# A change to a kernel

A Trainium2 kernel in Tile for eight cores. Each change is traced through the code before it is run; then its result is given, and at the end why.

## The inputs

From the reference program:

~~~python
D_MODEL = 2048
BATCH = 1
SEQ = 256
DEPTH = 1
CHUNK = 64
GLA_HEADS = 4
GLA_DK = D_MODEL // 2 // GLA_HEADS
GLA_DV = D_MODEL // GLA_HEADS
GLA_RANK = 16
GLA_TAU = 16.0
GMLP_BLOCK = 128
GMLP_GROUPS = 4
GMLP_DG = D_MODEL // GMLP_GROUPS
D_FF = ((8 * D_MODEL + 3 * 256 - 1) // (3 * 256)) * 256
PLE_DIM = 256
ALPHA = (2 * DEPTH) ** 0.25
BETA = (8 * DEPTH) ** -0.25
LN_EPS = 1e-5
SPLIT_SIZES = (
    GLA_HEADS * GLA_DK,
    GLA_HEADS * GLA_DK,
    GLA_HEADS * GLA_DV,
    GLA_HEADS * GLA_DV,
    GLA_HEADS * GLA_RANK,
    D_MODEL,
    D_MODEL,
    D_MODEL,
    D_MODEL,
)
D_IN = sum(SPLIT_SIZES)
kernel_name = "hybrid_gla_gmlp_deepnorm_block"
_first_inputs = setup_float32
_narrow_inputs = setup_float32
~~~

The reference program's inputs, by name, type and shape, before any split over the cores:

~~~text
x: bfloat16 [1, 256, 2048]
p: bfloat16 [1, 1, 256, 256]
ln0_g: bfloat16 [2048]
ln0_b: bfloat16 [2048]
w_in: bfloat16 [1, 2048, 14400]
b_in: bfloat16 [1, 14400]
w_f2: bfloat16 [1, 4, 16, 256]
b_f2: bfloat16 [1, 4, 256]
gla_norm_g: bfloat16 [1, 4, 512]
gmlp_ln_g: bfloat16 [1, 4, 512]
gmlp_ln_b: bfloat16 [1, 4, 512]
w_s: bfloat16 [1, 4, 128, 128]
b_s: bfloat16 [1, 4, 128]
w_o: bfloat16 [1, 2048, 2048]
ln1_g: bfloat16 [1, 2048]
ln1_b: bfloat16 [1, 2048]
w_gu: bfloat16 [1, 2048, 11264]
w_down: bfloat16 [1, 5632, 2048]
w_pg: bfloat16 [1, 2048, 2048]
b_pg: bfloat16 [1, 2048]
w_pu: bfloat16 [1, 256, 2048]
ln2_g: bfloat16 [1, 2048]
ln2_b: bfloat16 [1, 2048]
~~~

## The kernel

This version passes the check below. Parts that the changes do not touch are left out, as marked.

~~~python
import numpy as np
from concourse import mybir
import concourse.bass as bass
from concourse import replica_groups as rg
ALL = [list(range(8))]
BF = mybir.dt.bfloat16
F32 = mybir.dt.float32
I32 = mybir.dt.int32
AF = mybir.ActivationFunctionType
OP = mybir.AluOpType
PE_Q = mybir.EngineType.PE
ALPHA = 2.0 ** 0.25
EPS = 1e-5
C8 = ("core_a", "core_b", "hbm")
C4 = ("core_a", "core_b")
def input_shard_spec():
    return {
        "w_f2": (None, C4, None, "hbm"),
# ... lines 19 to 29 left out
    }
def _bf16(a):
    import ml_dtypes
    return np.asarray(a, dtype=ml_dtypes.bfloat16)
def kernel(tc, ins, outs):
# ... lines 35 to 51 stand in the diff
    def wdma(out_ap, in_ap, paced=True):
        i = nc.sync.dma_start(out=out_ap, in_=in_ap)
        if paced:
            if len(dmas) >= DEPTH:
                tc.add_manual_dep(i.ins, dmas[-DEPTH].ins.name,
# ... lines 57 to 60 left out
    def sdma(out_ap, in_ap):
        return wdma(out_ap, in_ap, paced=False)
    import contextlib
    with contextlib.ExitStack() as es:
        P = es.enter_context(tc.sbuf_pool(name="main", bufs=1))
        acc = es.enter_context(tc.psum_pool(name="acc", bufs=4))
        aux = es.enter_context(tc.psum_pool(name="aux", bufs=4))
        es.enter_context(tc.manual_schedule(engines={PE_Q}))
        def accT(shape, dt=F32, nm="acc"):
            return acc.tile(shape, dt, name=nm, tag="acc")
        def auxT(shape, dt=F32, nm="aux"):
# ... lines 72 to 91 stand in the diff
            kk = 16 // n_dma
            for q in range(n_dma):
                wdma(t[:, q * kk:(q + 1) * kk, c0:c0 + ncol],
                     w_in[q * kk * 128:(q + 1) * kk * 128, bass.ds(pid * step + base, ncol)]
                     .rearrange("(k p) n -> p k n", p=128))
        def wcols(nm, base, ncol, step, n_dma=4):
            t = sb([128, 16, ncol], BF, nm, "S" + nm)
            wload(t, 0, base, ncol, step, n_dma)
            return t
        wv = sb([128, 16, 272], BF, "wv", "Swv")
        brow = sb([128, 528], BF, "brow")
        V.memset(brow[:], 0.0)
        bs = sb([128, 128], BF, "bs")
        V.memset(bs[:], 0.0)
        wload(wv, 0, 2048, 256, 256)
# ... lines 107 to 119 stand in the diff
        sdma(vB[43:45, :], ins["gla_norm_g"][0, 0].rearrange("(k p) -> k p", p=128))
# ... lines 121 to 129 stand in the diff
        sdma(gzln[:, 1, :], ins["gmlp_ln_b"][0].broadcast_to([128, 256]))
        ws = sb([128, 128], BF, "ws")
        sdma(ws[:], ins["w_s"][0, 0])
        sdma(bs[0:1, :], ins["b_s"][0])
        wu = wcols("wu", 6208, 256, 256)
        wga = wcols("wga", 10304, 256, 256)
        wgb = wcols("wgb", 12352, 256, 256)
        wo = sb([128, 2, 2048], BF, "wo")
        for cb in range(2):
            for q in range(2):
                wdma(wo[:, cb, q * 1024:(q + 1) * 1024],
                     ins["w_o"][0, cb * 128:(cb + 1) * 128, q * 1024:(q + 1) * 1024])
        wpu = sb([128, 2, 256], BF, "wpu")
        sdma(wpu[:], ins["w_pu"][0].rearrange("(k p) n -> p k n", p=128))
        pin = sb([128, 2, 256], BF, "pin")
        sdma(pin[:], ins["p"][0, 0].rearrange("(b p) n -> p b n", p=128))
        g2r = sb([8, 2, 256], BF, "g2r")
        sdma(g2r[:, 0, :], ins["ln2_g"][0].rearrange("(k f) -> k f", f=256))
        sdma(g2r[:, 1, :], ins["ln2_b"][0].rearrange("(k f) -> k f", f=256))
        w_gu = ins["w_gu"][0]
        wgu = sb([128, 16, 1408], BF, "wgu")
        for c0, src, ncol, nd in ((0, 0, 256, 4), (768, 5632, 256, 4), (256, 256, 448, 8), (1024, 5632 + 256, 384, 8),
                                  (704, 5632 + 640, 64, 2)):
            kk = 16 // nd
            for q in range(nd):
                wdma(wgu[:, q * kk:(q + 1) * kk, c0:c0 + ncol],
                     w_gu[q * kk * 128:(q + 1) * kk * 128, bass.ds(pid * 704 + src, ncol)]
                     .rearrange("(k p) n -> p k n", p=128))
        wpg = sb([128, 16, 256], BF, "wpg", "Swz")
        for q in range(4):
            wdma(wpg[:, q * 4:(q + 1) * 4, :],
                 ins["w_pg"][0, q * 512:(q + 1) * 512, :].rearrange("(k p) n -> p k n", p=128))
        wd = [sb([128, 2, 2048], BF, "wd%d" % i, t) for i, t in enumerate(("Swv", "Swog", "Swu"))]
        V.memset(wd[2][64:128, 1, :], 0.0)
        for kt in range(6):
            n = 128 if kt < 5 else 64
            for q in range(2):
                wdma(wd[kt // 2][:n, kt % 2, q * 1024:(q + 1) * 1024],
                     ins["w_down"][0, kt * 128:kt * 128 + n, q * 1024:(q + 1) * 1024])
        def rsqrt16(nv, n, nm):
            y = sb([128, n], F32, nm + "_y")
            t = sb([128, n], F32, nm + "_t")
            V.tensor_scalar(y[:].bitcast(I32), nv.bitcast(I32), 1, None, op0=OP.arith_shift_right)
            V.tensor_scalar(y[:].bitcast(I32), y[:].bitcast(I32), -1.0, 1597463007.0 - 2.0 ** 30,
                            op0=OP.mult, op1=OP.add)
            for c in (3.0, 12.0):
                if n == 1:
                    V.tensor_scalar(t[:], y[:], y[:, 0:1], nv, op0=OP.mult, op1=OP.mult)
                else:
                    V.tensor_tensor(t[:], y[:], y[:], op=OP.mult)
                    V.tensor_tensor(t[:], t[:], nv, op=OP.mult)
                V.scalar_tensor_tensor(y[:], t[:], c, y[:], op0=OP.add, op1=OP.mult)
            return y
        def pair(dst, src, nm):
            with tc.collective(replica_groups=ALL, shared_outs=[dst], sems=1, alternate_barrier_sems=True,
                               stream=nm) as cc:
                (r,) = cc.sems
                for arm in tc.SwitchCoreId([mybir.EngineType.Pool], n=128):
                    pi = rg.get_cc_xor_peer_info(arm.logical, 1)
                    cc.remote_dma(dst, src, remote_sem=r, pid=pi.peer_pid, routing_id=pi.peer_routing_id,
                                  dma_engine_mask=pi.peer_dma_mask)
                    cc.wait_inc(r, bin(pi.peer_dma_mask).count("1"), acquire=[dst])
        def bcast(dst, src, stream=None, **kw):
            with tc.collective(replica_groups=ALL, shared_outs=[dst], sems=1, stream=stream) as cc:
# ... lines 194 to 199 stand in the diff
        V.memset(epsr[:, 0:1], 0.0)
        V.memset(epsr[:, 1:2], EPS)
        onesf = sb([128, 256], F32, "onesf")
        V.memset(onesf[:], 1.0)
        seg = [0, 128, 256, 512]
        KT = sb([128, 768], BF, "KT")
        V.memset(KT[:], 0.0)
# ... lines 207 to 209 left out
        warm_ps = auxT([128, 128], F32, "warm")
        def warm(n):
            for _ in range(n):
                T.matmul(warm_ps[:], lhsT=ones[:], rhs=ones[:], start=True, stop=True)
        vecA = sb([128, 32], F32, "vecA")
        pv = auxT([128, 32], BF, "pvA")
        T.transpose(pv[:, 0:32], vA[:], I_bf[0:32, 0:32])
        V.tensor_copy(vecA[:], pv[:])
        def gb(v0, v1):
            return [v.rearrange("p (n g) -> p g n", g=2).unsqueeze(2).broadcast_to([128, 2, 16, 8]) for v in (v0, v1)]
        def apply_ln(dst, n1, gv, bv):
            pT = auxT([128, 2, 128], BF, "pT")
            for g2 in range(2):
                T.transpose(pT[:, g2, :], n1[:, g2, :], I_bf)
# ... lines 224 to 267 stand in the diff
        def fg_t(b):
# ... lines 269 to 281 stand in the diff
        V.tensor_copy(vec[:], pv[:, 0:47])
        half_b = sb([128, 13], F32, "half_b")
        V.tensor_scalar(half_b[:], vec[:, 34:47], 0.5, None, op0=OP.mult)
        g4 = sb([128, 2], F32, "g4")
# ... lines 286 to 297 stand in the diff
        V.tensor_scalar(mn[:], fp[:], vec[:, 42:43], 0.0, op0=OP.add, op1=OP.min)
        A.activation(ab[:], ab[:], AF.Exp, scale=-1.0)
        A.activation(ab[:], ab[:], AF.Ln, bias=1.0)
        la = sb([128, 256], F32, "la")
        V.tensor_tensor(la[:], mn[:], ab[:], op=OP.subtract)
        B = sb([128, 256], F32, "Bc")
# ... lines 304 to 336 stand in the diff
                     start=True, stop=True)
# ... lines 338 to 394 stand in the diff
            V.tensor_scalar(zmv[:], zmv[:], 0.5, None, op0=OP.mult)
            V.tensor_tensor(zd[:], zst, zr, op=OP.subtract)
            zv = sb([128, 2], F32, "zv")
            V.scalar_tensor_tensor(zv[:], zd[:, 0::2], -0.25, zd[:, 0::2], op0=OP.mult, op1=OP.mult)
            V.scalar_tensor_tensor(zv[:], zv[:], -EPS, zmv[:, :, 1], op0=OP.add, op1=OP.subtract)
            zrs = rsqrt16(zv[:], 2, "zrs")
            V.tensor_scalar(zrs[:], zrs[:], 1.0 / 16.0, None, op0=OP.mult)
            for b in range(2):
                V.tensor_scalar(zn[:, b, :], gz[:, b, :], zmv[:, b, 0:1], zrs[:, b:b + 1],
# ... lines 404 to 409 stand in the diff
        gu = [sb([128, 2, 128], BF, "gu%d" % b) for b in range(2)]
        ta = [sb([128, 2, 128], BF, "ta%d" % b) for b in range(2)]
        tb = [sb([128, 2, 128], BF, "tb%d" % b) for b in range(2)]
        Pm = [sb([128, 2, 128], BF, "Pm%d" % b) for b in range(2)]
        yb = [sb([128, 2, 128], BF, "yb%d" % b) for b in range(2)]
        gps = {}
        def gate_mm(w, nm, b, cb):
            if cb == 0:
                gps[nm, b] = accT([128, 2, 128], F32, nm)
            featmm(gps[nm, b][:, cb, :], w, cb * 128, b)
            return gps[nm, b][:, cb, :]
        def u_part(b, cb):
            A.activation(gu[b][:, cb, :], gate_mm(wu, "up", b, cb), AF.Gelu, bias=vec[:, 36 + cb:37 + cb])
# ... lines 423 to 447 stand in the diff
            if use_v:
# ... lines 449 to 463 stand in the diff
        def red_sum(terms, nm):
            r = Red()
            r.nm = nm
            r.pr = auxT([128, 2, 128], F32, nm + "pr")
            for g2 in range(2):
                tt = terms(g2)
                for j, (l, rr) in enumerate(tt):
                    T.matmul(r.pr[:, g2, :], lhsT=l, rhs=rr, start=j == 0, stop=j == len(tt) - 1)
            m2 = sb([128, 2], F32, nm + "m2")
            junk = sb([128, 256], BF, nm + "j", "junk")
            prf = r.pr[:].rearrange("p a b -> p (a b)")
            A.activation(junk[:], prf, AF.Square, accum_out=m2[:, 1:2])
            V.reduce_sum(m2[:, 0:1], prf, axis=mybir.AxisListType.X)
            r.m2 = m2
            return r
        def red_stat(r):
# ... lines 480 to 488 stand in the diff
            V.tensor_scalar(n1[:], r.pr[:], me[:, 0:1], rs[:, 0:1], op0=OP.subtract, op1=OP.mult)
            return n1
        epsr256 = sb([128, 2], F32, "epsr256")
        V.memset(epsr256[:, 0:1], 0.0)
# ... lines 493 to 498 stand in the diff
            red[b] = red_sum(lambda g2: [(hO[b][:, g2::2], I_hi), (hO[b][:, g2::2], I_lo)] +
                             [(rv[b][:, R, g2::2], I_bf) for R in range(8)], "l1%d" % b)
        def ln1_stat(b):
            red[b].n1 = red_stat(red[b])
        def ln1_out(b):
            apply_ln(h1O[b][:], red[b].n1, gv1, bv1)
            bcast(h1T[b][:], h1O[b][:], stream="b%d" % b, repeat="R p f -> S p R f")
        pu = sb([128, 2, 256], BF, "pu")
        def ple_up():
            pT_ = auxT([128, 2, 256], BF, "ppT")
            for kb in range(2):
                for b in range(2):
                    T.transpose(pT_[:, kb, b * 128:(b + 1) * 128], pin[:, b, kb * 128:(kb + 1) * 128], I_bf)
            pTs = sb([128, 2, 256], BF, "pTs")
            V.tensor_copy(pTs[:], pT_[:])
            pup = auxT([128, 2, 256], F32, "pup")
            for cb in range(2):
                for kb in range(2):
                    T.matmul(pup[:, cb, :], lhsT=wpu[:, kb, cb * 128:(cb + 1) * 128], rhs=pTs[:, kb, :],
                             start=kb == 0, stop=kb == 1)
            V.tensor_scalar(pu[:], pup[:], 0.5, None, op0=OP.mult)
        G2 = sb([128, 2, 256], BF, "G2")
        def ln2_vecs():
            gp = auxT([128, 2, 256], F32, "gp")
            T.matmul(gp[:].rearrange("p a b -> p (a b)"), lhsT=R8, rhs=g2r[:].rearrange("p a b -> p (a b)"),
# ... lines 524 to 526 left out
        sd2 = [sb([128, 8, 288], BF, "sd2%d" % b, "sx%d" % b) for b in range(2)]
        rv2 = [sb([128, 8, 288], BF, "rv2%d" % b, "rx%d" % b) for b in range(2)]
        def gu_group(b, cg):
            ps = accT([128, 4, 128], F32, "gups")
            if cg < 2:
                cols = [c + (2 * cg + j) * 128 for c in (0, 768) for j in range(2)]
            else:
# ... lines 534 to 540 stand in the diff
                V.tensor_tensor(fT[b][:, 2 * cg:2 * cg + 2, :], sg[:], ps[:, 2:4, :], op=OP.mult)
            else:
                A.activation(sg[:, 0, :], ps[:, 0, :], AF.Silu)
                A.activation(sg[0:64, 1, :], ps[0:64, 2, :], AF.Silu)
                V.tensor_tensor(fT[b][:, 4, :], sg[:, 0, :], ps[:, 1, :], op=OP.mult)
                V.tensor_tensor(fT[b][0:64, 5, :], sg[0:64, 1, :], ps[64:128, 2, :], op=OP.mult)
        def pg_group(b):
# ... lines 548 to 554 stand in the diff
                A.activation(tg[:, cb, :], pg[:, cb, :], AF.Tanh, scale=0.5, bias=half_b[:, 11 + cb:12 + cb])
                V.scalar_tensor_tensor(sd2[b][:, :, 256 + cb:288:2],
                                       tg[:, cb, :].rearrange("p (s t) -> p s t", t=16), 1.0,
                                       pu[:, cb, b * 128:(b + 1) * 128].rearrange("p (s t) -> p s t", t=16),
                                       op0=OP.add, op1=OP.mult)
        def wd_group(b, g):
            ps = accT([128, 4, 128], F32, "wdps")
            for j in range(4):
                nb = g * 4 + j
                for kt in range(6):
                    T.matmul(ps[:, j, :], lhsT=wd[kt // 2][:, kt % 2, nb * 128:(nb + 1) * 128], rhs=fT[b][:, kt, :],
                             start=kt == 0, stop=kt == 5)
# ... lines 567 to 574 stand in the diff
            red[b + 2] = red_sum(lambda g2: [(h1O[b][:, g2::2], I_hi), (h1O[b][:, g2::2], I_lo)] +
                                 [(rv2[b][:, R, g2:256:2], I_bf) for R in range(8)] + [(plt[:, g2, :], I_bf)],
                                 "l2%d" % b)
        def ln2_out(b):
            n2 = red_stat(red[b + 2])
            y = sb([128, 256], BF, "y%d" % b)
# ... lines 581 to 637 stand in the diff
~~~

## The check

Each version is built for the chip and then run in the instruction-level simulator with its race detector on. The run must end, and the outputs must be finite and agree with the reference within bounds. A version can fail by a data race, a semaphore race, a deadlock, NaN or inf, wrong values, a read of memory that it has not written, or a refusal by the build. The simulator fills memory that was never written with NaN and refuses most reads of bytes that still belong to an earlier tile. Tile gives a tile its slot at its first write; tiles of one tag take their slots in the order in which the code first writes them, while other ready work may be reordered; a deadlock over slots is found when the kernel is built. The race detector takes semaphore waits and drains, with what follows from them, as order. Queue order serves between TensorE's matmuls and transposes, except in the row-tile case below; on another engine it does not order a compute instruction's write after an earlier compute instruction's read, whatever the distance. It also counts as data races, when nothing orders them, two engines on one PSUM bank and 32-partition quadrant, reads included; two matmuls from different row tiles of one tiling mode into one bank and quadrant; and two Pool instructions in which different Q7 cores both read or both write the same 16 partitions, the cores being counted from each operand's start partition. A wait on an engine's compute instruction covers its earlier compute instructions. Most reads of SBUF or PSUM bytes last written under another tensor's name are refused, padding included.

## Change 1, to the kernel above

~~~diff
--- before.py
+++ after.py
@@ -35,17 +35,16 @@
     nc = tc.nc
     out = outs[0]
     V, A, G, T = nc.vector, nc.scalar, nc.gpsimd, nc.tensor
-    pid = nc.sync.partition_id()
-    pid_v = nc.vector.partition_id()
     eye = np.eye(128, dtype=np.float32)
     ahi = float(_bf16(ALPHA).astype(np.float32))
     alo = float(_bf16(ALPHA - ahi).astype(np.float32))
     ii = np.arange(128)
     msk = ((ii[:, None] // 64) >= (ii[None, :] // 64)).astype(np.float32)
-    sel8 = (ii[:, None] // 8 == ii[None, :] // 8).astype(np.float32) / 8.0
+    sel8 = (ii[:, None] // 8 == ii[None, :] // 8).astype(np.float32) / 2048.0
     r8 = np.zeros((128, 128), np.float32)
     r8[:8] = (np.arange(8)[:, None] == (ii[None, :] % 8))
-    cbf_d = nc.inline_tensor(_bf16(np.concatenate([eye, ahi * eye, alo * eye, msk, r8], axis=1)), name="cbf")
+    eye_d = nc.inline_tensor(_bf16(eye), name="eye")
+    cbf_d = nc.inline_tensor(_bf16(np.concatenate([ahi * eye, alo * eye, msk, r8], axis=1)), name="cbf")
     cf_d = nc.inline_tensor(np.concatenate([sel8, eye], axis=1).astype(np.float32), name="cf32")
     dmas = []
     DEPTH = 4
@@ -72,20 +71,25 @@
             return aux.tile(shape, dt, name=nm, tag="aux")
         def sb(shape, dt, nm, tag=None):
             return P.tile(shape, dt, name=nm, tag=tag or nm)
-        xs = sb([128, 2, 256], BF, "xs")
-        for b in range(2):
-            nc.sync.dma_start(out=xs[:, b, :], in_=ins["x"][0, bass.ds(pid * 16 + b * 128, 16), :]
-                              .rearrange("t (n f) -> (t n) f", f=256))
-        cf = sb([128, 256], F32, "cf_s")
-        nc.scalar.dma_start(out=cf[:], in_=cf_d[:, :])
-        cbf = sb([128, 640], BF, "cbf_s")
-        nc.scalar.dma_start(out=cbf[:], in_=cbf_d[:, :])
-        I_bf, I_hi, I_lo, MSK = (cbf[:, i * 128:(i + 1) * 128] for i in range(4))
-        R8 = cbf[0:8, 512:640]
-        SEL, EYEF = cf[:, 0:128], cf[:, 128:256]
+        xh = [sb([128, 2048], BF, "xh%d" % b, "sx%d" % b) for b in range(2)]
+        for q in range(4):
+            nc.sync.dma_start(out=xh[0][:, q * 512:(q + 1) * 512], in_=ins["x"][0, 0:128, q * 512:(q + 1) * 512])
+        for q in range(2):
+            nc.sync.dma_start(out=xh[1][:, q * 1024:(q + 1) * 1024],
+                              in_=ins["x"][0, 128:256, q * 1024:(q + 1) * 1024])
+        I_t = sb([128, 128], BF, "eye_s")
+        nc.scalar.dma_start(out=I_t[:], in_=eye_d[:, :])
+        I_bf = I_t[:]
         vA = sb([32, 128], BF, "vA")
         nc.scalar.dma_start(out=vA[0:16, :], in_=ins["ln0_g"].rearrange("(k p) -> k p", p=128))
         nc.scalar.dma_start(out=vA[16:32, :], in_=ins["ln0_b"].rearrange("(k p) -> k p", p=128))
+        pid = nc.sync.partition_id()
+        pid_v = nc.vector.partition_id()
+        cf = sb([128, 256], F32, "cf_s")
+        cbf = sb([128, 512], BF, "cbf_s")
+        I_hi, I_lo, MSK = (cbf[:, i * 128:(i + 1) * 128] for i in range(3))
+        R8 = cbf[0:8, 384:512]
+        SEL, EYEF = cf[:, 0:128], cf[:, 128:256]
         w_in = ins["w_in"][0]
         b_in = ins["b_in"]
         def wload(t, c0, base, ncol, step, n_dma=4):
@@ -107,13 +111,14 @@
         wdma(wv[:, :, 256:272], w_in[:, bass.ds((pid // 2) * 16 + 6144, 16)].rearrange("(k p) n -> p k n", p=128))
         sdma(brow[0:1, 0:256], b_in[:, bass.ds(pid * 256 + 2048, 256)])
         sdma(brow[0:1, 256:272], b_in[:, bass.ds((pid // 2) * 16 + 6144, 16)])
-        wk = wcols("wk", 1024, 128, 128, 2)
+        wf2 = sb([16, 128], BF, "wf2")
+        sdma(wf2[:], ins["w_f2"][0, 0])
+        sdma(brow[0:1, 272:528], b_in[:, bass.ds(pid * 256 + 8256, 256)])
+        wz = wcols("wz", 8256, 256, 256)
         vB = sb([47, 128], BF, "vB")
         sdma(vB[32:33, :], b_in[:, bass.ds(pid * 128, 128)])
         sdma(vB[33:34, :], b_in[:, bass.ds(pid * 128 + 1024, 128)])
         sdma(vB[42:43, :], ins["b_f2"][0])
-        wf2 = sb([16, 128], BF, "wf2")
-        sdma(wf2[:], ins["w_f2"][0, 0])
         for i, base in enumerate((4096, 6208, 10304, 12352)):
             sdma(vB[34 + 2 * i:36 + 2 * i, :],
                  b_in[0, bass.ds(pid * 256 + base, 256)].rearrange("(k p) -> k p", p=128))
@@ -121,9 +126,10 @@
         sdma(vB[45:47, :], ins["b_pg"][0].rearrange("(k p) -> k p", p=128))
         sdma(vB[0:16, :], ins["ln1_g"][0].rearrange("(k p) -> k p", p=128))
         sdma(vB[16:32, :], ins["ln1_b"][0].rearrange("(k p) -> k p", p=128))
+        wk = wcols("wk", 1024, 128, 128, 2)
+        sdma(cbf[:], cbf_d[:, :])
         wq = wcols("wq", 0, 128, 128, 2)
-        sdma(brow[0:1, 272:528], b_in[:, bass.ds(pid * 256 + 8256, 256)])
-        wz = wcols("wz", 8256, 256, 256)
+        sdma(cf[:], cf_d[:, :])
         gzln = sb([128, 2, 256], BF, "gzln")
         wog = wcols("wog", 4096, 256, 256)
         sdma(gzln[:, 0, :], ins["gmlp_ln_g"][0].broadcast_to([128, 256]))
@@ -194,6 +200,20 @@
                 (r,) = cc.sems
                 inc = cc.remote_dma_broadcast_einops(dst, src, remote_sem=r, **kw)
                 cc.wait_inc(r, inc, acquire=[dst])
+        def to_rank0(dst, src, stream):
+            with tc.collective(replica_groups=ALL, shared_outs=[dst[:]], sems=1, stream=stream) as cc:
+                (s,) = cc.sems
+                for arm in tc.SwitchCoreId([mybir.EngineType.Pool], n=128):
+                    r = arm.logical % 8
+                    if r:
+                        pi = rg.get_cc_xor_peer_info(arm.logical, r)
+                        cc.remote_dma(dst[:, r, :], src[:], remote_sem=s, pid=pi.peer_pid,
+                                      routing_id=pi.peer_routing_id, dma_engine_mask=pi.peer_dma_mask)
+                    else:
+                        n = sum(bin(rg.get_cc_xor_peer_info(arm.logical + q, q).peer_dma_mask).count("1")
+                                for q in range(1, 8))
+                        cc.wait_entry_barrier(synchronizes=[dst[:]])
+                        cc.wait_inc(s, n, acquire=[dst[:]])
         ones = sb([128, 128], BF, "ones")
         V.memset(ones[:], 1.0)
         epsr = sb([128, 2], F32, "epsr")
@@ -224,44 +244,43 @@
             o = dst.rearrange("p (t n g) -> p g t n", g=2, n=8)
             V.tensor_tensor(o, pT[:].rearrange("p g (t n) -> p g t n", n=8), gv, op=OP.mult)
             V.tensor_tensor(o, o, bv, op=OP.add)
-        hO = [sb([128, 256], BF, "hO%d" % b) for b in range(2)]
-        hT = [sb([128, 8, 256], BF, "hT%d" % b) for b in range(2)]
-        m0 = sb([128, 2, 2], F32, "m0")
-        for b in range(2):
-            s6 = sb([128, 6], F32, "ln0s%d" % b)
-            V.bn_stats(s6[:], xs[:, b, :])
-            V.bn_aggr(m0[:, b, :], s6[:])
-        m0q = sb([128, 2], F32, "m0q")
-        V.tensor_tensor(m0q[:], m0[:, :, 0], m0[:, :, 0], op=OP.mult)
-        V.tensor_tensor(m0[:, :, 1], m0[:, :, 1], m0q[:], op=OP.add)
-        p20 = auxT([128, 4], F32, "p20")
-        T.matmul(p20[:], lhsT=SEL, rhs=m0[:].rearrange("p a b -> p (a b)"), start=True, stop=True)
-        me0 = sb([128, 2, 2], F32, "me0")
-        V.tensor_copy(me0[:].rearrange("p a b -> p (a b)"), p20[:])
-        nv0 = sb([128, 2], F32, "nv0")
-        V.tensor_tensor(nv0[:], me0[:, :, 0], me0[:, :, 0], op=OP.mult)
-        V.tensor_tensor(nv0[:], me0[:, :, 1], nv0[:], op=OP.subtract)
-        rs0 = sb([128, 2], F32, "rs0")
-        A.activation(rs0[:], nv0[:], AF.Ln, bias=epsr[:, 1:2])
-        A.activation(rs0[:], rs0[:], AF.Exp, scale=-0.5)
-        gv0, bv0 = gb(vecA[:, 0:16], vecA[:, 16:32])
-        for b in range(2):
-            n0 = sb([128, 2, 128], BF, "n0%d" % b)
-            V.tensor_scalar(n0[:], xs[:, b, :].rearrange("p (g f) -> p g f", g=2), me0[:, b, 0:1], rs0[:, b:b + 1],
-                            op0=OP.subtract, op1=OP.mult)
-            apply_ln(hO[b][:], n0, gv0, bv0)
-            bcast(hT[b][:], hO[b][:], stream="g%d" % b, repeat="R p f -> S p R f")
+        hT = [sb([128, 16, 128], BF, "hT%d" % b) for b in range(2)]
+        n0 = [sb([128, 2048], BF, "n0%d" % b, "rx%d" % b) for b in range(2)]
+        m0 = [sb([128, 2], F32, "m0%d" % b) for b in range(2)]
+        rs0 = [sb([128, 1], F32, "rs0%d" % b) for b in range(2)]
+        ACT_K = (2, 5, 8, 11, 14)
+        def ln0_stats(b):
+            s6 = sb([128, 4, 6], F32, "ln0s%d" % b)
+            for q in range(4):
+                V.bn_stats(s6[:, q, :], xh[b][:, q * 512:(q + 1) * 512])
+            V.bn_aggr(m0[b][:], s6[:].rearrange("p a b -> p (a b)"))
+            A.activation(rs0[b][:], m0[b][:, 1:2], AF.Ln, bias=epsr[:, 1:2])
+            A.activation(rs0[b][:], rs0[b][:], AF.Exp, scale=-0.5)
+        def ln0_chunk(b, q):
+            c = slice(q * 512, (q + 1) * 512)
+            V.tensor_scalar(n0[b][:, c], xh[b][:, c], m0[b][:, 0:1], rs0[b][:, 0:1], op0=OP.subtract, op1=OP.mult)
+            pT = auxT([128, 4, 128], BF, "pT")
+            for j in range(4):
+                k = 4 * q + j
+                T.transpose(pT[:, j, :], n0[b][:, k * 128:(k + 1) * 128], I_bf)
+                if k in ACT_K:
+                    A.activation(hT[b][:, k, :], pT[:, j, :], AF.Identity, scale=vecA[:, k:k + 1],
+                                 bias=vecA[:, 16 + k:17 + k])
+                else:
+                    V.tensor_scalar(hT[b][:, k, :], pT[:, j, :], vecA[:, k:k + 1], vecA[:, 16 + k:17 + k],
+                                    op0=OP.mult, op1=OP.add)
+        warm(30)
+        ln0_stats(0)
         def hk(t, k):
-            return t[:].rearrange("p r f -> p (r f)")[:, k::16]
-        warm(60)
+            return t[:, k, :]
         def featmm(ps, w, c0, b):
             for k in range(16):
                 T.matmul(ps, lhsT=w[:, k, c0:c0 + 128], rhs=hk(hT[b], k), start=k == 0, stop=k == 15)
-        def tokmm(ps, w, b0, b):
-            n = w.shape[2]
-            T.matmul(ps, lhsT=ones[:], rhs=brow[:, b0:b0 + n], start=True, stop=False)
+        def tokmm(ps, w, b0, b, c0=0, n=None):
+            n = n or w.shape[2]
             for k in range(16):
-                T.matmul(ps, lhsT=hk(hT[b], k), rhs=w[:, k, :], start=False, stop=k == 15)
+                T.matmul(ps, lhsT=hk(hT[b], k), rhs=w[:, k, c0:c0 + n], start=k == 0, stop=False)
+            T.matmul(ps, lhsT=ones[:], rhs=brow[:, b0:b0 + n], start=False, stop=True)
         vv = sb([128, 2, 256], BF, "vv")
         fgT = sb([16, 256], BF, "fgT")
         fg = [sb([128, 16], BF, "fg%d" % b) for b in range(2)]
@@ -269,13 +288,29 @@
             pf = auxT([16, 128], BF, "pf")
             T.transpose(pf[:], fg[b][:], I_bf)
             V.tensor_copy(fgT[:, b * 128:(b + 1) * 128], pf[:])
+        vp0 = accT([128, 256], F32, "vp")
+        ln0_chunk(0, 0)
+        for q in range(4):
+            if q < 3:
+                ln0_chunk(0, q + 1)
+            for k in range(4 * q, 4 * q + 4):
+                T.matmul(vp0[:], lhsT=hk(hT[0], k), rhs=wv[:, k, 0:256], start=k == 0, stop=False)
+        T.matmul(vp0[:], lhsT=ones[:], rhs=brow[:, 0:256], start=False, stop=True)
+        A.copy(vv[:, 0, :], vp0[:])
+        ln0_stats(1)
+        for q in range(4):
+            ln0_chunk(1, q)
+        vp1 = accT([128, 256], F32, "vp")
+        tokmm(vp1[:], wv, 0, 1, 0, 256)
+        A.copy(vv[:, 1, :], vp1[:])
         for b in range(2):
-            vp = accT([128, 272], F32, "vp")
-            tokmm(vp[:], wv, 0, b)
-            V.tensor_copy(fg[b][:], vp[:, 256:272])
-            A.copy(vv[:, b, :], vp[:, 0:256])
-            if b == 1:
-                fg_t(0)
+            fq = auxT([128, 16], F32, "fq")
+            tokmm(fq[:], wv, 256, b, 256, 16)
+            V.tensor_copy(fg[b][:], fq[:])
+        hO = [sb([128, 256], BF, "hO%d" % b) for b in range(2)]
+        for b in range(2):
+            V.tensor_copy(hO[b][:].rearrange("p (t k) -> p t k", k=16),
+                          hT[b][:, :, bass.ds(pid_v * 16, 16)].rearrange("p k t -> p t k"))
         vec = sb([128, 47], F32, "vec")
         pv = auxT([128, 47], BF, "pvB")
         T.transpose(pv[:, 0:47], vB[:], I_bf[0:47, 0:47])
@@ -286,12 +321,27 @@
         V.tensor_scalar(g4[:], vec[:, 43:45], 0.25, None, op0=OP.mult)
         vg1 = sb([128, 16], F32, "vg1")
         V.tensor_scalar(vg1[:], vec[:, 0:16], 1.0 / 16.0, None, op0=OP.mult)
-        kp = accT([128, 2, 128], F32, "kp")
-        featmm(kp[:, 0, :], wk, 0, 0)
+        gz = sb([128, 2, 256], BF, "gz")
+        send1 = sb([128, 196], I32, "send1")
+        recv1 = sb([128, 196], I32, "recv1")
+        send2 = sb([128, 2], F32, "send2")
+        recv2 = sb([128, 2], F32, "recv2")
+        sA, rA = send1[:, 0:192].bitcast(BF), recv1[:, 0:192].bitcast(BF)
+        zst, zr = send1[:, 192:196].bitcast(F32), recv1[:, 192:196].bitcast(F32)
+        zps = {}
+        def z_mm(b):
+            zps[b] = accT([128, 256], F32, "zp")
+            tokmm(zps[b][:], wz, 272, b)
+        def z_post(b):
+            A.activation(gz[:, b, :], zps[b][:], AF.Gelu)
+            zs6 = sb([128, 6], F32, "zs6%d" % b)
+            V.bn_stats(zs6[:], gz[:, b, :])
+            V.bn_aggr(zst[:, 2 * b:2 * b + 2], zs6[:])
+        fg_t(0)
         fg_t(1)
+        z_mm(0)
         fp = auxT([128, 256], F32, "fp")
         T.matmul(fp[:], lhsT=wf2[:], rhs=fgT[:], start=True, stop=True)
-        featmm(kp[:, 1, :], wk, 0, 1)
         ab = sb([128, 256], F32, "ab")
         mn = sb([128, 256], F32, "mn")
         A.activation(ab[:], fp[:], AF.Abs, bias=vec[:, 42:43])
@@ -304,33 +354,40 @@
         V.tensor_tensor_scan(B[:], onesf[:], la[:], 0.0, op0=OP.mult, op1=OP.add)
         Cn = sb([128, 4], F32, "Cn")
         V.tensor_scalar(Cn[:], B[:, 63::64], 1.0 / 16.0, None, op0=OP.mult)
+        z_mm(1)
+        kp = accT([128, 2, 128], F32, "kp")
+        for b in range(2):
+            featmm(kp[:, b, :], wk, 0, b)
+        E = sb([128, 768], BF, "E")
+        for n in range(4):
+            w = 64 * (n + 1)
+            A.activation(E[:, seg[n]:seg[n] + w], B[:, 0:w], AF.Exp, scale=-1.0 / 16.0, bias=Cn[:, n:n + 1])
         kT = sb([128, 256], BF, "kT")
         V.tensor_scalar(kT[:], kp[:].rearrange("p a b -> p (a b)"), vec[:, 33:34], None, op0=OP.add)
+        for n in range(4):
+            w = 64 * (n + 1)
+            V.tensor_tensor(KT[:, seg[n]:seg[n] + w], E[:, seg[n]:seg[n] + w], kT[:, 0:w], op=OP.mult)
         qp = accT([128, 2, 128], F32, "qp")
         for b in range(2):
             featmm(qp[:, b, :], wq, 0, b)
         qT = sb([128, 256], BF, "qT")
         V.tensor_scalar(qT[:], qp[:].rearrange("p a b -> p (a b)"), vec[:, 32:33], 1.0 / 16.0,
                         op0=OP.add, op1=OP.mult)
-        E = sb([128, 768], BF, "E")
-        for n in range(4):
-            w = 64 * (n + 1)
-            A.activation(E[:, seg[n]:seg[n] + w], B[:, 0:w], AF.Exp, scale=-1.0 / 16.0, bias=Cn[:, n:n + 1])
-            V.tensor_tensor(KT[:, seg[n]:seg[n] + w], E[:, seg[n]:seg[n] + w], kT[:, 0:w], op=OP.mult)
-        gz = sb([128, 2, 256], BF, "gz")
-        send1 = sb([128, 384], BF, "send1")
-        recv1 = sb([128, 384], BF, "recv1")
-        send2 = sb([128, 6], F32, "send2")
-        recv2 = sb([128, 6], F32, "recv2")
-        zst, zr = send2[:, 2:6], recv2[:, 2:6]
-        def z_block(b):
-            zp = accT([128, 256], F32, "zp")
-            tokmm(zp[:], wz, 272, b)
-            A.activation(gz[:, b, :], zp[:], AF.Gelu)
-            zs6 = sb([128, 6], F32, "zs6%d" % b)
-            V.bn_stats(zs6[:], gz[:, b, :])
-            V.bn_aggr(zst[:, 2 * b:2 * b + 2], zs6[:])
-        z_block(0)
+        z_post(0)
+        z_post(1)
+        sil = [sb([128, 2, 128], BF, "sil%d" % b) for b in range(2)]
+        to = [sb([128, 2, 128], BF, "to%d" % b) for b in range(2)]
+        ogb = [sb([128, 2, 128], BF, "ogb%d" % b) for b in range(2)]
+        ogp = {}
+        def og_part(b, cb):
+            if cb == 0:
+                ogp[b] = accT([128, 2, 128], F32, "ogp")
+            featmm(ogp[b][:, cb, :], wog, cb * 128, b)
+            A.activation(to[b][:, cb, :], ogp[b][:, cb, :], AF.Tanh, scale=0.5, bias=half_b[:, cb:cb + 1])
+            V.tensor_scalar(ogb[b][:, cb, :], ogp[b][:, cb, :], vec[:, 34 + cb:35 + cb], None, op0=OP.add)
+            if cb == 1:
+                V.scalar_tensor_tensor(sil[b][:], to[b][:], 1.0, ogb[b][:], op0=OP.add, op1=OP.mult)
+        og_part(0, 0)
         ap_ = auxT([128, 384], F32, "ap")
         for n in range(4):
             T.matmul(ap_[:, n * 64:(n + 1) * 64], lhsT=KT[:, seg[n]:seg[n] + 128], rhs=qT[:, n * 64:(n + 1) * 64],
@@ -338,57 +395,32 @@
         for n in (2, 3):
             T.matmul(ap_[:, 128 + n * 64:192 + n * 64], lhsT=KT[:, seg[n] + 128:seg[n] + 256],
                      rhs=qT[:, n * 64:(n + 1) * 64], start=True, stop=True)
-        V.tensor_copy(send1[:], ap_[:])
+        V.tensor_copy(sA, ap_[:])
         pair(recv1[:], send1[:], "x1")
-        z_block(1)
         wsm = sb([128, 128], BF, "wsm")
         V.tensor_tensor(wsm[:], ws[:], MSK, op=OP.mult)
-        pw = auxT([128, 128], BF, "pw")
-        T.transpose(pw[:], wsm[:], I_bf)
         wsT = sb([128, 128], BF, "wsT")
-        V.tensor_copy(wsT[:], pw[:])
-        sil = [sb([128, 2, 128], BF, "sil%d" % b) for b in range(2)]
-        def og_half(b):
-            ogp = accT([128, 2, 128], F32, "ogp")
-            for cb in range(2):
-                featmm(ogp[:, cb, :], wog, cb * 128, b)
-            to = sb([128, 2, 128], BF, "to%d" % b)
-            ogb = sb([128, 2, 128], BF, "ogb%d" % b)
-            for cb in range(2):
-                A.activation(to[:, cb, :], ogp[:, cb, :], AF.Tanh, scale=0.5, bias=half_b[:, cb:cb + 1])
-                V.tensor_scalar(ogb[:, cb, :], ogp[:, cb, :], vec[:, 34 + cb:35 + cb], None, op0=OP.add)
-            V.scalar_tensor_tensor(sil[b][:], to[:], 1.0, ogb[:], op0=OP.add, op1=OP.mult)
-        og_half(0)
+        def ws_t():
+            pw = auxT([128, 128], BF, "pw")
+            T.transpose(pw[:], wsm[:], I_bf)
+            V.tensor_copy(wsT[:], pw[:])
         Ab = sb([128, 384], BF, "Ab")
-        V.tensor_tensor(Ab[:], send1[:], recv1[:], op=OP.add)
-        op_ = auxT([128, 2, 256], F32, "op")
-        for cb in range(2):
-            T.matmul(op_[:, cb, :], lhsT=vv[:, 0, cb * 128:(cb + 1) * 128], rhs=Ab[:, 0:256], start=True, stop=False)
-            T.matmul(op_[:, cb, 128:256], lhsT=vv[:, 1, cb * 128:(cb + 1) * 128], rhs=Ab[:, 256:384],
-                     start=False, stop=True)
         osq = sb([128, 2, 256], BF, "osq")
-        A.activation(osq[:], op_[:], AF.Square)
         og_ = sb([128, 2, 256], BF, "og_")
-        for cb in range(2):
-            V.tensor_scalar(og_[:, cb, :], op_[:, cb, :], g4[:, cb:cb + 1], None, op0=OP.mult)
-        def o_stats():
-            ssp = auxT([128, 2], F32, "ssp")
-            for b in range(2):
-                for cb in range(2):
-                    T.matmul(ssp[:, b:b + 1], lhsT=osq[:, cb, b * 128:(b + 1) * 128], rhs=ones[:, 0:1],
-                             start=cb == 0, stop=cb == 1)
-            V.tensor_copy(send2[:, 0:2], ssp[:])
-            pair(recv2[:], send2[:], "x2")
         zn = sb([128, 2, 256], BF, "zn")
         orb = sb([128, 2, 128], F32, "orb")
-        def after_x2():
-            ov = sb([128, 2], F32, "ov")
-            V.tensor_tensor(ov[:], send2[:, 0:2], recv2[:, 0:2], op=OP.add)
-            V.tensor_scalar(ov[:], ov[:], -1.0 / 512.0, -EPS, op0=OP.mult, op1=OP.add)
-            ors_ = rsqrt16(ov[:], 2, "ors")
-            for bb in range(2):
-                V.tensor_scalar(orb[:, bb, :], onesf[:, 0:128], ors_[:, bb:bb + 1], 1.0 / 16.0,
-                                op0=OP.mult, op1=OP.mult)
+        def o_mm():
+            V.tensor_tensor(Ab[:], sA, rA, op=OP.add)
+            op_ = auxT([128, 2, 256], F32, "op")
+            for cb in range(2):
+                T.matmul(op_[:, cb, :], lhsT=vv[:, 0, cb * 128:(cb + 1) * 128], rhs=Ab[:, 0:256], start=True,
+                         stop=False)
+                T.matmul(op_[:, cb, 128:256], lhsT=vv[:, 1, cb * 128:(cb + 1) * 128], rhs=Ab[:, 256:384],
+                         start=False, stop=True)
+            A.activation(osq[:], op_[:], AF.Square)
+            for cb in range(2):
+                V.tensor_scalar(og_[:, cb, :], op_[:, cb, :], g4[:, cb:cb + 1], None, op0=OP.mult)
+        def z_norm():
             zmv = sb([128, 2, 2], F32, "zmv")
             zd = sb([128, 4], F32, "zd")
             V.tensor_tensor(zmv[:].rearrange("p a b -> p (a b)"), zst, zr, op=OP.add)
@@ -404,6 +436,20 @@
                                 op0=OP.subtract, op1=OP.mult)
                 V.tensor_tensor(zn[:, b, :], zn[:, b, :], gzln[:, 0, :], op=OP.mult)
                 V.tensor_tensor(zn[:, b, :], zn[:, b, :], gzln[:, 1, :], op=OP.add)
+        def o_stats():
+            ssp = auxT([128, 2], F32, "ssp")
+            for b in range(2):
+                for cb in range(2):
+                    T.matmul(ssp[:, b:b + 1], lhsT=osq[:, cb, b * 128:(b + 1) * 128], rhs=ones[:, 0:1],
+                             start=cb == 0, stop=cb == 1)
+            V.tensor_scalar(send2[:], ssp[:], -1.0 / 512.0, -EPS / 2.0, op0=OP.mult, op1=OP.add)
+            pair(recv2[:], send2[:], "x2")
+            ov = sb([128, 2], F32, "ov")
+            V.tensor_tensor(ov[:], send2[:], recv2[:], op=OP.add)
+            ors_ = rsqrt16(ov[:], 2, "ors")
+            for bb in range(2):
+                V.tensor_scalar(orb[:, bb, :], onesf[:, 0:128], ors_[:, bb:bb + 1], 1.0 / 16.0,
+                                op0=OP.mult, op1=OP.mult)
         mT = [sb([128, 2, 128], BF, "mT%d" % b) for b in range(2)]
         sd = [sb([128, 8, 256], BF, "sd%d" % b, "sx%d" % b) for b in range(2)]
         rv = [sb([128, 8, 256], BF, "rv%d" % b, "rx%d" % b) for b in range(2)]
@@ -423,25 +469,26 @@
         def ga_part(b, cb):
             A.activation(ta[b][:, cb, :], gate_mm(wga, "gap", b, cb), AF.Tanh, scale=0.5,
                          bias=half_b[:, 4 + cb:5 + cb])
-        def gate_pre(b):
-            rbp = auxT([128, 128], F32, "rbp")
-            T.matmul(rbp[:], lhsT=orb[:, b, :], rhs=EYEF, start=True, stop=True)
+        def spatial(b):
             sgp = auxT([128, 2, 128], F32, "sgp")
             for cb in range(2):
                 T.matmul(sgp[:, cb, :], lhsT=ones[:], rhs=bs[:], start=True, stop=False)
                 T.matmul(sgp[:, cb, :], lhsT=zn[:, b, cb * 128:(cb + 1) * 128], rhs=wsT[:], start=False, stop=True)
-            ya = sb([128, 2, 128], BF, "ya%d" % b)
-            V.tensor_tensor(ya[:], og_[:, :, b * 128:(b + 1) * 128], sil[b][:], op=OP.mult)
-            V.tensor_tensor(ya[:], ya[:], rbp[:].unsqueeze(1).broadcast_to([128, 2, 128]), op=OP.mult)
-            V.scalar_tensor_tensor(Pm[b][:], ta[b][:], 1.0, ya[:], op0=OP.add, op1=OP.mult)
             V.scalar_tensor_tensor(yb[b][:], gu[b][:], 0.5, sgp[:], op0=OP.mult, op1=OP.mult)
+        def gla_pre(b):
+            V.tensor_tensor(Pm[b][:], og_[:, :, b * 128:(b + 1) * 128], sil[b][:], op=OP.mult)
+            V.scalar_tensor_tensor(Pm[b][:], ta[b][:], 1.0, Pm[b][:], op0=OP.add, op1=OP.mult)
+        def gla_rs(b):
+            rbp = auxT([128, 128], F32, "rbp")
+            T.matmul(rbp[:], lhsT=orb[:, b, :], rhs=EYEF, start=True, stop=True)
+            V.tensor_tensor(Pm[b][:], Pm[b][:], rbp[:].unsqueeze(1).broadcast_to([128, 2, 128]), op=OP.mult)
         def gb_part(b, cb):
             A.activation(tb[b][:, cb, :], gate_mm(wgb, "gbp", b, cb), AF.Tanh, scale=0.5,
                          bias=half_b[:, 6 + cb:7 + cb])
-        def m_part(b, cb):
-            Q = sb([128, 128], BF, "Q%d%d" % (b, cb))
-            V.scalar_tensor_tensor(Q[:], tb[b][:, cb, :], 1.0, yb[b][:, cb, :], op0=OP.add, op1=OP.mult)
-            V.tensor_tensor(mT[b][:, cb, :], Pm[b][:, cb, :], Q[:], op=OP.add)
+        def m_q(b, cb):
+            V.scalar_tensor_tensor(yb[b][:, cb, :], tb[b][:, cb, :], 1.0, yb[b][:, cb, :], op0=OP.add, op1=OP.mult)
+        def m_add(b):
+            V.tensor_tensor(mT[b][:], Pm[b][:], yb[b][:], op=OP.add)
         def evict_send(dst, ps, g, use_v):
             o = dst[:, :, 0:256].rearrange("p s (t k) -> p s t k", k=16)[:, :, :, 4 * g:4 * g + 4]
             i = ps[:].rearrange("p k (s t) -> p s t k", t=16)
@@ -449,15 +496,15 @@
                 V.tensor_copy(o, i)
             else:
                 A.copy(o, i)
-        def wo_half(b):
-            for g in range(4):
-                ps = accT([128, 4, 128], F32, "wops")
-                for j in range(4):
-                    nb = g * 4 + j
-                    for cb in range(2):
-                        T.matmul(ps[:, j, :], lhsT=wo[:, cb, nb * 128:(nb + 1) * 128], rhs=mT[b][:, cb, :],
-                                 start=cb == 0, stop=cb == 1)
-                evict_send(sd[b], ps, g, g % 2 == 0)
+        def wo_group(b, g):
+            ps = accT([128, 4, 128], F32, "wops")
+            for j in range(4):
+                nb = g * 4 + j
+                for cb in range(2):
+                    T.matmul(ps[:, j, :], lhsT=wo[:, cb, nb * 128:(nb + 1) * 128], rhs=mT[b][:, cb, :],
+                             start=cb == 0, stop=cb == 1)
+            evict_send(sd[b], ps, g, g % 2 == 0)
+        def wo_send(b):
             bcast(rv[b][:], sd[b][:], stream="a%d" % b, rearrange="R p S f -> S p R f")
         class Red:
             pass
@@ -480,9 +527,9 @@
             p2 = auxT([128, 2], F32, r.nm + "p2")
             T.matmul(p2[:], lhsT=SEL, rhs=epsr256[:], start=True, stop=False)
             T.matmul(p2[:], lhsT=SEL, rhs=r.m2[:], start=False, stop=True)
+            nv = sb([128, 1], F32, r.nm + "nv")
             me = sb([128, 2], F32, r.nm + "me")
-            V.tensor_scalar(me[:], p2[:], 1.0 / 256.0, None, op0=OP.mult)
-            nv = sb([128, 1], F32, r.nm + "nv")
+            V.tensor_copy(me[:], p2[:])
             V.tensor_scalar(nv[:], me[:, 0:1], me[:, 0:1], me[:, 1:2], op0=OP.mult, op1=OP.subtract)
             rs = rsqrt16(nv[:], 1, r.nm + "rs")
             n1 = sb([128, 2, 128], BF, r.nm + "n1")
@@ -493,6 +540,8 @@
         V.memset(epsr256[:, 1:2], EPS * 256.0)
         h1O = [sb([128, 256], BF, "h1O%d" % b) for b in range(2)]
         h1T = [sb([128, 8, 256], BF, "h1T%d" % b, "hy%d" % b) for b in range(2)]
+        def hy(t, k):
+            return t[:].rearrange("p r f -> p (r f)")[:, k::16]
         gv1, bv1 = gb(vg1[:], vec[:, 16:32])
         red = {}
         def ln1_sum(b):
@@ -534,7 +583,7 @@
                 cols = [512, 768 + 512, 640]
             for j, c in enumerate(cols):
                 for k in range(16):
-                    T.matmul(ps[:, j, :], lhsT=wgu[:, k, c:c + 128], rhs=hk(h1T[b], k), start=k == 0, stop=k == 15)
+                    T.matmul(ps[:, j, :], lhsT=wgu[:, k, c:c + 128], rhs=hy(h1T[b], k), start=k == 0, stop=k == 15)
             sg = sb([128, 2, 128], BF, "sg%d%d" % (b, cg), "sg%d" % cg)
             if cg < 2:
                 A.activation(sg[:], ps[:, 0:2, :], AF.Silu)
@@ -548,7 +597,7 @@
             pg = accT([128, 2, 128], F32, "pgps")
             for cb in range(2):
                 for k in range(16):
-                    T.matmul(pg[:, cb, :], lhsT=wpg[:, k, cb * 128:(cb + 1) * 128], rhs=hk(h1T[b], k),
+                    T.matmul(pg[:, cb, :], lhsT=wpg[:, k, cb * 128:(cb + 1) * 128], rhs=hy(h1T[b], k),
                              start=k == 0, stop=k == 15)
             tg = sb([128, 2, 128], BF, "tg%d" % b, "tg")
             for cb in range(2):
@@ -567,8 +616,9 @@
             evict_send(sd2[b], ps, g, g % 2 == 0)
         def wd_send(b):
             bcast(rv2[b][:], sd2[b][:], stream="c%d" % b, rearrange="R p S f -> S p R f")
-        yall = [sb([128, 8, 256], BF, "yall%d" % b, "hy%d" % b) for b in range(2)]
+        yall = [sb([128, 8, 256], BF, "yall%d" % b, ("Swga", "Swgb")[b]) for b in range(2)]
         def ln2_sum(b):
+            V.memset(yall[b][:], 0.0)
             plt = sb([128, 2, 128], BF, "plt%d" % b)
             V.tensor_copy(plt[:].rearrange("p g (t r) -> p g t r", r=8),
                           rv2[b][:, :, 256:288].rearrange("p r (t g) -> p g t r", g=2))
@@ -581,57 +631,73 @@
             n2f = n2[:].rearrange("p a b -> p (a b)")
             V.tensor_tensor(y[:], n2f, G2[:, 0, :], op=OP.mult)
             V.tensor_tensor(y[:], y[:], G2[:, 1, :], op=OP.add)
-            bcast(yall[b][:], y[:], stream="d%d" % b, repeat="R p f -> S p R f")
-            nc.sync.dma_start(
-                out=out[0, b * 128:(b + 1) * 128, :].rearrange("t d -> (t d)").rearrange("(r p f) -> p r f", r=8, p=128),
-                in_=yall[b][:])
+            to_rank0(yall[b], y, "d%d" % b)
+            o3 = out[0, b * 128:(b + 1) * 128, :].rearrange("t d -> (t d)").rearrange("(r p f) -> p r f", r=8, p=128)
+            nc.sync.dma_start(out=o3[:, 0, :], in_=y[:])
+            nc.sync.dma_start(out=o3[:, 1:8, :], in_=yall[b][:, 1:8, :])
+        og_part(0, 1)
+        ws_t()
         u_part(0, 0)
         u_part(0, 1)
-        o_stats()
-        after_x2()
+        o_mm()
         ga_part(0, 0)
         ga_part(0, 1)
+        o_stats()
+        gla_pre(0)
+        z_norm()
         gb_part(0, 0)
-        gate_pre(0)
-        m_part(0, 0)
         gb_part(0, 1)
-        m_part(0, 1)
-        og_half(1)
-        wo_half(0)
+        spatial(0)
+        m_q(0, 0)
+        m_q(0, 1)
+        og_part(1, 0)
+        og_part(1, 1)
         u_part(1, 0)
+        gla_rs(0)
+        m_add(0)
         u_part(1, 1)
+        for g in range(4):
+            wo_group(0, g)
+        wo_send(0)
         ga_part(1, 0)
         ga_part(1, 1)
+        gla_pre(1)
+        spatial(1)
+        gla_rs(1)
         gb_part(1, 0)
-        gate_pre(1)
+        m_q(1, 0)
         ln1_sum(0)
-        m_part(1, 0)
         gb_part(1, 1)
+        m_q(1, 1)
+        m_add(1)
+        ple_up()
         ln1_stat(0)
-        m_part(1, 1)
-        ple_up()
-        wo_half(1)
+        wo_group(1, 0)
+        wo_group(1, 1)
         ln1_out(0)
+        wo_group(1, 2)
+        wo_group(1, 3)
+        wo_send(1)
         ln2_vecs()
         gu_group(0, 0)
         ln1_sum(1)
+        gu_group(0, 1)
         ln1_stat(1)
-        gu_group(0, 1)
+        gu_group(0, 2)
         ln1_out(1)
-        gu_group(0, 2)
         pg_group(0)
         for g in range(4):
             wd_group(0, g)
         wd_send(0)
         gu_group(1, 0)
+        ln2_sum(0)
         gu_group(1, 1)
-        ln2_sum(0)
+        ln2_out(0)
         gu_group(1, 2)
         pg_group(1)
-        ln2_out(0)
         for g in range(4):
             wd_group(1, g)
         wd_send(1)
-        warm(16)
+        warm(45)
         ln2_sum(1)
         ln2_out(1)
~~~

### Trace

1. Hunks in order.
 - Constants: `sel8` is divided by 2048, the eye becomes its own tensor `eye_d`, and `cbf_d` loses it.
 - Loads: `xs` goes; `xh[b]` [128,2048] BF takes tags `sx0/1`; `cbf` is [128,512]; `pid`, `pid_v` move down.
 - Weight order: `wf2`, `wz` come earlier, and `cbf`, `cf` load by `sdma`.
 - `to_rank0` is new.
 - LN0 runs whole on each core: `hT` [128,16,128], `n0` in tags `rx0/1`, `pT` in `aux`.
 - `tokmm` puts its bias last; `vp`, `fq`, `hO` are rewritten.
 - z statistics move to `send1` (I32, 196 words); `send2` is 2 wide.
 - The GLA, gate and `wo` helpers are split.
 - `red_stat` copies `p2`; `hy` serves `h1T`.
 - `yall` takes tags `Swga/Swgb`; the final schedule is reordered.

2. Constants. `cbf` holds hi, lo, mask, r8 at 0, 128, 256, 384. `I_hi, I_lo, MSK` slice 0..2 and `R8 = cbf[0:8, 384:512]`, which agrees. SEL now gives sum/(8·256), so `V.tensor_copy(me[:], p2[:])` replaces the factor 1/256; the epsilon is 8·256·EPS/2048 = EPS. The other SEL user printed, `p20`, is removed. `sdma(cbf[:], ...)` and `sdma(cf[:], ...)` stand before the first readers (`wsm`, `gla_rs`), so Tile sees the writes first.

3. LN0 numbers. `s6` holds four 512-column records, aggregated over 24 values into mean and variance. `rs0 = exp(-0.5·ln(var+EPS))`, with `epsr[:,1:2]` set earlier. Chunk 0 writes `n0[:,0:512]`, k=0..3; chunk 3 writes columns 1536:2048, k=12..15. `vecA[:, k]` and `vecA[:, 16+k]` are gamma and beta of feature k·128+p, which is the partition after the transpose. All 16 k are written.

4. Can VectorE and ScalarE collide on `pT`? In chunk 0, k=2 goes to ScalarE while k=0,1,3 go to VectorE, on one 1024-byte tile in one bank; transposes j+1 write there too. The Trainium skill's PSUM page counts read against read as a collision. Tile's bank tracker serializes any same-bank pair of two engines within a tensor, so these are ordered. A bf16 transpose writes aligned pairs at unit step, even length 128, so nothing lands astray.

5. `vp0` accumulation. `start=k == 0` holds only for k=0; transposes between its matmuls go to other banks, so their clearing of bits does not reach it. The bias matmul ends the group; only row 0 of `brow` is nonzero, against all-ones lhsT. `fq` takes weights 256:272 with bias `brow[:, 256:272]`; z takes `brow[:, 272:528]`, written by the moved `sdma`.

6. `hO`. The copy gives `hO[p, t*16+k] = hT[p, k, 16*pid+t]`. The old layout was (t n g) with k=2n+g, the same. `hy` keeps `[:, k::16]` for `h1T`, whose layout is unchanged.

7. Shared tags. `xh`, `sd`, `sd2` share `sx`: 4096, 4096, 4608 bytes; `sd` is first written in `wo_group(0,0)`, long after the `n0` reads of `xh`. `n0`, `rv`, `rv2` share `rx`. Could a peer write `rv` while `n0` is read here? `rv` is in `shared_outs`, whose readiness follows the release, as it already did between `rv` and `rv2`. `yall` (4096) fits the 8192-byte slots of `wga/wgb`, whose last readers are `ga_part(1,1)` and `gb_part(1,1)`, before `ln2_sum(0)`.

8. PSUM slots. `warm_ps` keeps one `aux` slot until `warm(45)`, leaving three. The tightest place is `ln1_sum(0)`, then `ple_up`: `pr`, `ppT`, `pup` are three, and `p2` waits for `ppT`, freed by a copy that needs only `pin`. For `acc`: `zp0, zp1, kp, qp` are four and `ogp` waits for one; `z_post(0)` needs only `zp0` and frees it. No cycle forms.

9. DMA queue against PE order. `wpg` in `Swz` waits for `z_mm(1)`, whose operands were queued earlier. `wd[1]` waits for `og_part(1,1)` and `wd[2]` for `u_part(1,1)`; what precedes these on PE (`zn`, `wsT`, `orb`, `wu`, `wga`, `wgb`) uses loads queued before `wd`, and Pool collectives. It runs through.

10. `send1`. 192 words bitcast to 384 BF; `ap_` fills 0:256 and then 256:384, so `V.tensor_copy(sA, ap_[:])` writes all. Words 192:196 come from `z_post(0)` and `z_post(1)`, traced before `pair(recv1[:], send1[:], "x1")`. All 196 words are written. `send2` is -ss/512 - EPS/2 per core; the sum of two gives the old expression.

11. Gate algebra. Pm = (ta+1)·og·sil, then times `rbp`; yb = 0.5·gu·sgp, then (tb+1)·yb; the sum is `mT`. Order holds for block 0 (`gla_pre`, `spatial`, `m_q`, `gla_rs`, `m_add`) and for block 1, where both `m_q` precede `m_add(1)`; `sil[1]` is complete before `gla_pre(1)`.

12. `to_rank0`. Core r uses xor r and reaches rank 0, writing `dst[:, r, :]`; rank 0 sums the masks of its seven senders, matching the increments. Rank 0 sends nothing, and `cc.wait_entry_barrier(...)` stands in its arm. `V.memset(yall[b][:], 0.0)` precedes the collective, so slices 1:8 are finite on all cores, and slice 0 of the output comes from `y`. Other cores write finite but partial outputs; which core's output is compared is not printed, and the shape of the change (slice 0 from own `y`) presumes rank 0.

13. Could the entry barrier of `d0` be met by a later collective's signals? A sender does not wait for the other senders, and `to_rank0` lacks `alternate_barrier_sems=True`, which `pair` has. The following collectives are on streams `c1` and `d1`, other names. Whether barrier semaphores are shared between streams is not in the printed lines, and the Trainium skill does not say. This stays an open risk without a proven failure.

14. Space. `xs`, the small `n0`, `ya`, `Q` and the old `yall` sharing go; `eye_s` adds 256 bytes. On balance the main pool shrinks.

15. Weighing. No certain fault was found. The riskiest new access is the remote write into `yall[:, r, :]` on rank 0, closed by the memset before the collective together with `shared_outs=[dst[:]]` and `cc.wait_inc(s, n, acquire=[dst[:]])`. The leftover risks are barrier semaphore reuse and the output on other cores. The forecast is a pass.

Verdict before the run: it passes the check (chance of passing: 68 in 100).

### Result

The version passed the check.

## Why change 1 passed

A near version read memory that it had not written, or went out of bounds:

~~~text
concourse.bass_interp.WorkerFailure: Worker process crashed during simulation: 2 (exit code 1), 3 (exit code 1), 4 (exit code 1), 5 (exit code 1), 6 (exit code 1), 7 (exit code 1), 8 (exit code 1)
Worker 2 raised RuntimeError: Attempt to read data for sbuf tensor yall0_975 (id: 117) accessed memory that's potentially conflicting with
- wga_180 (line 73, id: 24)
(The other workers' errors are in this exception's `raised`, and on stderr.)
~~~

From that version to this one:

~~~diff
--- before.py
+++ after.py
@@ -619,4 +619,5 @@
         yall = [sb([128, 8, 256], BF, "yall%d" % b, ("Swga", "Swgb")[b]) for b in range(2)]
         def ln2_sum(b):
+            V.memset(yall[b][:], 0.0)
             plt = sb([128, 2, 128], BF, "plt%d" % b)
             V.tensor_copy(plt[:].rearrange("p g (t r) -> p g t r", r=8),
~~~

The fragile place is the last DMA, `in_=yall[b][:, 1:8, :]`, which every core executes. In `to_rank0` only cores with nonzero `r` send, each into rank 0's `dst[:, r, :]`. Nothing arrives on the other seven cores, so without a local write their `yall` bytes still belong to the tag's previous tile.

In the near version workers 2 to 8 crash, seven of eight, and worker 1 is not listed. Worker 2's message names `yall0_975` against `wga_180`; `yall[0]` takes tag `Swga`, the tag of `wga`. The reading instruction is not named; likely it is that output DMA.

The only differing line, `V.memset(yall[b][:], 0.0)`, makes all eight slices `yall`'s own on every core before the read. It comes in `ln2_sum`, before the collective. On rank 0, `shared_outs` appears meant to keep arrivals behind it, though the printed lines do not show how. `wait_inc` itself executes nothing; it is `acquire=[dst[:]]` that makes the output DMA wait for the count.

The deciding rule, from the check and the message, is that most reads of bytes still holding an earlier tile are refused, as this one was. In the kernel before the change, `bcast(yall[b][:], y[:], ...)` pushed every slice to every core, so no memset was needed.

On a chip. No chip run of this version is shown, and a pass in the simulator leaves that open.

The trace in hindsight. The forecast was right. Step 12 decided it: only rank 0 receives, and the memset precedes the collective, so the other cores read written bytes. It argued from finiteness; the message shows that ownership of the `wga` bytes is the test. The pass settles for the simulator step 13's doubt about barrier semaphores and step 12's doubt about the partial outputs of other cores. Step 7's "readiness follows the release" for `rv` and step 13 rested on barrier behaviour that the printed lines do not show.

To carry over. When a broadcast that filled a buffer on every core becomes a send to one core, check on each non-receiving core who writes that buffer before a read that all cores still execute, especially if the buffer also moves to another tile's slot.
